# A change to a kernel

A Trainium2 kernel in Tile. Each change is traced through the code before it is run; then its result is given, and at the end why.

## The inputs

From the reference program:

~~~python
D_MODEL = 1024
BATCH = 1
SEQ = 512
DEPTH = 1
N_HEADS = 8
HEAD_DIM = 64
V_DIM = 2 * HEAD_DIM
QK_WIDTH = N_HEADS * 2 * HEAD_DIM
D_ATTN = N_HEADS * V_DIM
Q_BLOCK = 128
ROPE_THETA = 10000.0
D_RNN = D_MODEL
N_RNN_BLOCKS = 8
RNN_BLOCK = D_RNN // N_RNN_BLOCKS
CONV_WIDTH = 4
LRU_C = 8.0
D_FF = 4 * D_MODEL
N_BRANCH = 2
IN_COLS = 2 * D_RNN + 2 * QK_WIDTH + D_ATTN + N_BRANCH * D_MODEL
N_MOD = 6
NORM_EPS = 1e-6
kernel_name = "hybrid_rglru_diffattn_gated_block"
_first_inputs = setup_inputs
~~~

The reference program's inputs, by name, type and shape:

~~~text
x: float32 [1, 512, 1024]
c: float32 [1, 1024]
positions: int32 [1, 512]
w_ada: float32 [1, 1024, 6144]
b_ada: float32 [1, 6144]
w_in: float32 [1, 1024, 7168]
conv_w: float32 [1, 4, 1024]
conv_b: float32 [1, 1024]
rglru_wa: float32 [1, 8, 128, 128]
rglru_ba: float32 [1, 1024]
rglru_wx: float32 [1, 8, 128, 128]
rglru_bx: float32 [1, 1024]
rglru_lambda: float32 [1, 1024]
q_norm_gain: float32 [1, 64]
k_norm_gain: float32 [1, 64]
lambda_q1: float32 [1, 64]
lambda_k1: float32 [1, 64]
lambda_q2: float32 [1, 64]
lambda_k2: float32 [1, 64]
subln_gain: float32 [1, 128]
w_proj_rnn: float32 [1, 1024, 1024]
w_proj_attn: float32 [1, 1024, 1024]
w_out: float32 [1, 1024, 1024]
w_ff1: float32 [1, 1024, 4096]
w_ff2: float32 [1, 4096, 1024]
~~~

## The kernel

This version passes the check below.

~~~python
import math
import numpy as np
import concourse.bass as bass
import concourse.tile as tile
from concourse import mybir
from concourse.masks import make_identity, make_causal_mask
F32 = mybir.dt.float32
F32R = mybir.dt.float32r
BF16 = mybir.dt.bfloat16
I32 = mybir.dt.int32
AF = mybir.ActivationFunctionType
ALU = mybir.AluOpType
AX = mybir.AxisListType
P = 128
S = 512
D = 1024
KC = D // P
TB = S // P
NH = 8
EPS = 1e-6
LAM_INIT = 0.8 - 0.6 * math.exp(-0.3 * 0)
PLAN = ("g0/s0 s1/g1 g2/g3 s2/s3/q1 s4 g4 t1/s5 g5/s6 q2 s7 v1 g6/t2 p0/g7/p1 p2/p3/q3 p4/p5/p6/t3/"
        "p7/m0/m1 m2/m3/m4/m5/m6 m7")
UNITS = [4.25, 5.25, 6.0, 6.75, 5.75, 5.25, 1.75, 5.5]
STEPS = 14
OUT_AT = 2
QT0 = 1
ADA = (2, 4)
HP = 130
TABLES = 4
DV0, DV1 = (0,), (0,)
NWARM, NWARM2 = 2, 1
RSQRT_MAGIC = 0x5F3759DF
V_CW, V_CB, V_BA, V_BX, V_LAM, V_BADA, V_SUB = 0, 32, 40, 48, 56, 64, 112
N_VEC = 113
def build(tc, out, x, xT_in, c, pos, vecs, reps, ada, w_xr, w_xr7, w_qk, w_v, w_gr, w_gm, w_lru,
          w_pr, w_pa, w_out, w_ff1, w_ff2):
    nc = tc.nc
    from contextlib import ExitStack
    with ExitStack() as es:
        const = es.enter_context(tc.tile_pool(name="const", bufs=1))
        wpool = es.enter_context(tc.tile_pool(name="w", bufs=3))
        big = es.enter_context(tc.tile_pool(name="big", bufs=1))
        tmp = es.enter_context(tc.tile_pool(name="tmp", bufs=1))
        psum = es.enter_context(tc.tile_pool(name="ps", bufs=1, space=bass.MemoryType.PSUM))
        mix_es = ExitStack()
        mix = mix_es.enter_context(tc.tile_pool(name="mix", bufs=1))
        B_Q, B_Y, B_M, B_H, B_V, B_T, B_A, B_R = 12, 24, 8, 16, 8, 4, 6, 5
        def slot(tag, bufs, name, dt=F32):
            return (big if tag in "mh" else mix).tile([P, S], dt, name=name, tag=tag, bufs=bufs)
        def t_(name, dt=F32, tag="t"):
            return (tmp if tag == "t" else mix).tile([P, S], dt, name=name, tag=tag,
                                                     bufs=dict(t=B_T, a=B_A, r=B_R)[tag])
        def tiny(name, n, dt=F32):
            return tmp.tile([P, n], dt, name=name, tag=f"s{n}", bufs=4 if n >= 32 else 12)
        def bank(name, tag="mm", bufs=4, dt=F32):
            return psum.tile([P, S], dt, name=name, tag=tag, bufs=bufs)
        def rsqrt(dst, src, n, mul, eps, name):
            eng = nc.vector
            v = tiny(name + "v", n)
            eng.tensor_scalar(v, src, mul, eps, op0=ALU.mult, op1=ALU.add)
            y = tiny(name + "y0", n, I32)
            eng.tensor_scalar(y, v.bitcast(I32), -0.5, float(RSQRT_MAGIC), op0=ALU.mult, op1=ALU.add)
            y = y.bitcast(F32)
            for it in range(3):
                a = tiny(f"{name}a{it}", n)
                eng.tensor_tensor(a, y, y, op=ALU.mult)
                b = tiny(f"{name}b{it}", n)
                y2 = dst if it == 2 else tiny(f"{name}y{it + 1}", n)
                eng.scalar_tensor_tensor(b, a, -0.5, v, op0=ALU.mult, op1=ALU.mult)
                eng.scalar_tensor_tensor(y2, b, 1.5, y, op0=ALU.add, op1=ALU.mult)
                y = y2
        def after(later, earlier):
            tc.add_manual_dep(later.ins, earlier.ins.name,
                              mybir.DependencyInfo(mybir.DependencyClass.NoSync, mybir.DependencyReason.DATA),
                              reason="activation tables")
        def f32(t):
            return t.bitcast(F32)
        n_unit = [0]
        last_wh = [None]
        def load_w(src, n=1024):
            u = n_unit[0]
            n_unit[0] += 1
            w = wpool.tile([P, 1024], F32, name=f"w{u}", tag="w", bufs=3)
            nc.sync.dma_start(w[:, :n], src)
            wh = wpool.tile([P, 1024], F32R, name=f"wh{u}", tag="wh", bufs=2)
            wl = wpool.tile([P, 1024], F32R, name=f"wl{u}", tag="wl", bufs=2)
            with tc.high_priority(HP):
                i_w = nc.scalar.copy(wh[:, :n], w[:, :n])
                nc.vector.tensor_tensor(wl[:, :n], w[:, :n], f32(wh)[:, :n], op=ALU.subtract)
            last_wh[0] = i_w
            return wh, wl
        def mm3(ps, lh, ll, rh, rl, first, last, more=False):
            nc.tensor.matmul(ps, lh, rh, start=first, stop=False, skip_group_check=more)
            nc.tensor.matmul(ps, lh, rl, start=False, stop=False, skip_group_check=more)
            nc.tensor.matmul(ps, ll, rh, start=False, stop=last, skip_group_check=more)
        def project(src, act, name):
            wh, wl = load_w(src)
            ps = bank(name)
            for k in range(KC):
                c0 = slice(k * P, (k + 1) * P)
                mm3(ps, wh[:, c0], wl[:, c0], act[k][0], act[k][1], k == 0, k == KC - 1)
            return ps
        def split_l(dst, src, h):
            return nc.vector.tensor_tensor(dst, src, f32(h), op=ALU.subtract)
        c_sb = [t_(f"c_sb{i}") for i in range(2)]
        for i in range(2):
            nc.sync.dma_start(c_sb[i][0:1, :], c[:, i * S:(i + 1) * S])
        xt = [[slot("y", B_Y, f"x{i}_{j}") for j in range(2)] for i in range(TB)]
        for i in range(TB):
            for j in range(2):
                nc.sync.dma_start(xt[i][j], x[i][:, j * S:(j + 1) * S])
        vec = const.tile([P, N_VEC], F32, name="vec")
        nc.sync.dma_start(vec, vecs)
        ones = const.tile([P, P], F32, name="ones")
        nc.vector.memset(ones, 1.0)
        eps_t = const.tile([P, 1], F32, name="eps_t")
        nc.vector.memset(eps_t, EPS)
        ident = const.tile([P, P], F32, name="ident")
        make_identity(nc, ident)
        mask = const.tile([P, S], BF16, name="mask")
        nc.vector.memset(mask, 0.0)
        make_causal_mask(nc, mask[:, S - P:], 1e30)
        cb = const.tile([P, D], F32, name="cb")
        for i in range(2):
            pc = bank(f"pc{i}")
            nc.tensor.matmul(pc, ones[0:1, :], c_sb[i][0:1, :], start=True, stop=True)
            last_silu = nc.scalar.activation(cb[:, i * S:(i + 1) * S], pc, AF.Silu)
        warm = tiny("warm", 1)
        after(nc.scalar.activation(warm, eps_t, AF.Sqrt), last_silu)
        bada = const.tile([P, 48], F32, name="bada")
        nc.vector.tensor_copy(bada, vec[:, V_BADA:V_BADA + 48])
        for j in (1, 4):
            nc.vector.tensor_scalar(bada[:, j * 8:j * 8 + 8], vec[:, V_BADA + j * 8:V_BADA + j * 8 + 8],
                                    1.0, None, op0=ALU.add)
        mod = const.tile([P, 48], F32, name="mod")
        def ada_chunk(j, k):
            col = j * 8 + k
            w = wpool.tile([P, D], F32, name=f"ada{col}", tag="w", bufs=3)
            nc.sync.dma_start(w, ada[j, k])
            nc.vector.tensor_tensor_reduce(w, w, cb, 1.0, bada[:, col:col + 1], op0=ALU.mult,
                                           op1=ALU.add, accum_out=mod[:, col:col + 1])
        def ada_halves(j, k, prev=None):
            col = j * 8 + k
            start = bada[:, col:col + 1]
            for i in range(2):
                w = slot("q", B_Q, f"ada{col}_{i}")
                cols = slice(i * S, (i + 1) * S)
                nc.sync.dma_start(w, ada[j, k][:, cols])
                end = mod[:, col:col + 1] if i else tiny(f"adah{col}", 1)
                i_ = nc.vector.tensor_tensor_reduce(w, w, cb[:, cols], 1.0, start, op0=ALU.mult,
                                                    op1=ALU.add, accum_out=end)
                start = end
                if prev is not None:
                    after(i_, prev)
        def mcol(j, k):
            return mod[:, j * 8 + k:j * 8 + k + 1]
        ss = const.tile([P, TB], F32, name="ss")
        ssj = const.tile([P, TB, 2], F32, name="ssj")
        for i in range(TB):
            for j in range(2):
                if j == 0:
                    nc.scalar.activation(t_(f"sqx{i}_{j}"), xt[i][j], AF.Square, accum_out=ssj[:, i, j:j + 1])
                else:
                    nc.vector.tensor_tensor_reduce(t_(f"sqx{i}_{j}", tag="a"), xt[i][j], xt[i][j], 1.0, 0.0,
                                                   op0=ALU.mult, op1=ALU.add, accum_out=ssj[:, i, j:j + 1])
        ada_halves(1, 0)
        def warm_pe(i, prev=None):
            m = nc.tensor.matmul(bank(f"warm{i}", "o", 1), ones, xt[TB - 1][1], start=True, stop=True)
            if prev is not None:
                after(m, prev)
        for i in range(NWARM):
            warm_pe(i)
        nc.vector.tensor_tensor(ss, ssj[:, :, 0], ssj[:, :, 1], op=ALU.add)
        rs = const.tile([P, TB], F32, name="rs")
        rv, ry, ra = (tiny(f"rx{i}", TB) for i in range(3))
        nc.vector.tensor_scalar(rv, ss, 1.0 / D, EPS, op0=ALU.mult, op1=ALU.add)
        nc.scalar.activation(ry, ss, AF.Sqrt, bias=eps_t, scale=1.0 / D)
        nc.vector.reciprocal(ry, ry)
        nc.vector.tensor_tensor(ra, ry, ry, op=ALU.mult)
        nc.vector.scalar_tensor_tensor(ra, ra, -0.5, rv, op0=ALU.mult, op1=ALU.mult)
        nc.vector.scalar_tensor_tensor(rs, ra, 1.5, ry, op0=ALU.add, op1=ALU.mult)
        def bcast_cols(src, name, *where):
            dg = t_(name + "d")
            nc.vector.tensor_tensor(dg.rearrange("p (a b) -> p a b", b=P),
                                    ident[:, None, :].to_broadcast([P, TB, P]),
                                    src[:, :, None].to_broadcast([P, TB, P]), op=ALU.mult)
            pb = bank(name, *where)
            nc.tensor.matmul(pb, ones, dg, start=True, stop=True)
            return pb
        def scale_x(j, cols, dve, p_act=None):
            last = None
            for i in range(TB):
                t = xt[i][j][:, cols]
                if i in dve:
                    last = nc.vector.tensor_scalar(t, t, rs[:, i:i + 1], None, op0=ALU.mult)
                else:
                    i_ = nc.scalar.activation(t, t, AF.Copy, scale=rs[:, i:i + 1])
                    if p_act is not None:
                        after(i_, p_act)
            return last
        first_dve = scale_x(0, slice(0, P), (0, 2))
        ada_halves(0, 0, first_dve)
        NK = 7
        xr_ps = [bank(f"xr{n}", *(("mm", 4) if n < 4 else ("sc", 2) if n < 6 else ("o", 1))) for n in range(NK)]
        h = []
        tables_after, split0 = [], []
        def first_chunk(k):
            if k:
                ada_halves(1, k, split0[0])
                ada_halves(0, k)
            w = load_w(w_xr[k], NK * P)
            pt = bank(f"xT{k}", "tp", 1)
            for i in range(TB):
                tr = nc.tensor.transpose(pt[:, i * P:(i + 1) * P], xt[i][k // 4][:, (k % 4) * P:(k % 4 + 1) * P], ident)
            if k == 0:
                for i in range(NWARM2):
                    warm_pe(NWARM + i, tr)
            hh = slot("h", B_H, f"hh{k}", F32R)
            i_ = nc.scalar.activation(hh, pt, AF.Identity, bias=mcol(0, k), scale=mcol(1, k))
            if k:
                after(i_, last_wh[0])
            f = t_(f"hf{k}")
            i_h = nc.scalar.activation(f, pt, AF.Identity, bias=mcol(0, k), scale=mcol(1, k))
            hl = slot("h", B_H, f"hl{k}", F32R)
            i_l = split_l(hl, f, hh)
            tables_after.append(i_h)
            split0.append(i_l)
            h.append((hh, hl))
            if k < 2:
                if k == 0:
                    scale_x(0, slice(P, 2 * P), DV0, i_h)
                scale_x(k, slice(2 * P if k == 0 else 0, S), DV1, i_h)
            return w
        nxt = first_chunk(0)
        rep = mix.tile([P, 6, 64], F32, name="rep", tag="a", bufs=B_A)
        nc.sync.dma_start(rep, reps)
        pos_i = const.tile([P, TB], I32, name="pos_i")
        nc.sync.dma_start(pos_i, pos)
        for k in range(KC):
            wh, wl = nxt
            if k + 1 < KC:
                nxt = first_chunk(k + 1)
            for n in range(NK):
                c0 = slice(n * P, (n + 1) * P)
                mm3(xr_ps[n], wh[:, c0], wl[:, c0], *h[k], k == 0, k == KC - 1)
        def vtiny(name, n=8):
            return const.tile([P, n], F32, name=name)
        lamv = vec[:, V_LAM:V_LAM + 8]
        ab = vtiny("sp_ab")
        after(nc.scalar.activation(ab, lamv, AF.Abs), tables_after[TABLES])
        ex = vtiny("sp_ex")
        nc.scalar.activation(ex, ab, AF.Exp, scale=-1.0)
        den = vtiny("sp_den")
        nc.vector.tensor_scalar(den, ex, 2.0, None, op0=ALU.add)
        nc.vector.reciprocal(den, den)
        sv = vtiny("sp_s")
        nc.vector.tensor_tensor(sv, ex, den, op=ALU.mult)
        sq = vtiny("sp_sq")
        nc.vector.tensor_tensor(sq, sv, sv, op=ALU.mult)
        pl = vtiny("sp_p")
        nc.vector.tensor_scalar(pl, sq, 1.0 / 15, None, op0=ALU.mult)
        for d in (13, 11, 9, 7, 5, 3):
            nc.vector.scalar_tensor_tensor(pl, pl, 1.0 / d, sq, op0=ALU.add, op1=ALU.mult)
        nc.vector.scalar_tensor_tensor(pl, pl, 1.0, sv, op0=ALU.add, op1=ALU.mult)
        mx = vtiny("sp_mx")
        after(nc.vector.tensor_scalar(mx, lamv, -4.0, 0.0, op0=ALU.mult, op1=ALU.max), split0[TABLES])
        sp4 = vtiny("sp4")
        nc.vector.scalar_tensor_tensor(sp4, pl, 8.0, mx, op0=ALU.mult, op1=ALU.add)
        lam2 = const.tile([P, 2], F32, name="lam2")
        for i in range(2):
            lj = t_(f"lj{i}")[:, :64]
            i_ = nc.vector.tensor_tensor_reduce(lj, rep[:, 2 + 2 * i], rep[:, 3 + 2 * i], 1.0, 0.0,
                                                op0=ALU.mult, op1=ALU.add, accum_out=lam2[:, i:i + 1])
            after(i_, split0[TABLES])
        lame = const.tile([P, 2], F32, name="lame")
        nc.scalar.activation(lame, lam2, AF.Exp)
        nlam = const.tile([P, 1], F32, name="nlam")
        nc.vector.tensor_tensor(nlam, lame[:, 1:2], lame[:, 0:1], op=ALU.subtract)
        nc.vector.tensor_scalar(nlam, nlam, -LAM_INIT, None, op0=ALU.add)
        sg = const.tile([P, 1], F32, name="sg")
        i_ = nc.vector.tensor_scalar(sg, vec[:, V_SUB:V_SUB + 1], 1.0 - LAM_INIT, None, op0=ALU.mult)
        inv_freq = (np.float32(10000.0) ** (-np.arange(0, 64, 2, dtype=np.float32) / np.float32(64))).astype(np.float32)
        posf = const.tile([P, TB], F32, name="posf")
        after(nc.vector.tensor_copy(posf, pos_i), split0[TABLES])
        R = [P, TB, 32]
        def rtile(name):
            return mix.tile(R, F32, name=name, tag="a", bufs=B_A)
        fr = rtile("fr")
        for i in range(32):
            nc.gpsimd.memset(fr[:, :, i:i + 1], float(inv_freq[i]))
        ang = rtile("ang")
        nc.vector.tensor_tensor(ang, fr, posf[:, :, None].to_broadcast(R), op=ALU.mult)
        kk = rtile("kk")
        big_c = 12582912.0
        nc.vector.tensor_scalar(kk, ang, 1.0 / (2 * math.pi), big_c, op0=ALU.mult, op1=ALU.add)
        nc.vector.tensor_scalar(kk, kk, -big_c, None, op0=ALU.add)
        rest = 2 * math.pi
        r2 = lambda t: t.rearrange("p a b -> p (a b)")
        for i, bits in enumerate((5, 13, 21, 45)):
            part = round(rest * 2.0 ** bits) / 2.0 ** bits if i < 3 else rest
            rest -= part
            nc.vector.scalar_tensor_tensor(r2(ang), r2(kk), -part, r2(ang), op0=ALU.mult, op1=ALU.add)
        PI = 3.1415925
        nc.vector.tensor_scalar(ang, ang, PI, -PI, op0=ALU.min, op1=ALU.max)
        half_pi = const.tile([P, 1], F32, name="half_pi")
        nc.vector.memset(half_pi, math.pi / 2)
        sn = rtile("sn")
        nc.scalar.activation(sn, ang, AF.Sin)
        nc.scalar.activation(ang, ang, AF.Abs)
        cs = rtile("cs")
        nc.scalar.activation(cs, ang, AF.Sin, bias=half_pi, scale=-1.0)
        ct = const.tile([P, TB, 2, 64], F32, name="ct")
        st = const.tile([P, TB, 2, 64], F32, name="st")
        gq = rtile("gq").rearrange("p a b -> p (a b)").rearrange("p (a b) -> p a b", b=64)
        nc.vector.tensor_scalar(gq[:, 0], rep[:, 0], -0.125, None, op0=ALU.mult)
        nc.vector.tensor_copy(gq[:, 1], rep[:, 1])
        for m in range(2):
            for hf in range(2):
                g_own = gq[:, m, hf * 32:hf * 32 + 32][:, None, :].to_broadcast(R)
                g_oth = gq[:, m, 32 - hf * 32:64 - hf * 32][:, None, :].to_broadcast(R)
                nc.vector.tensor_tensor(ct[:, :, m, hf * 32:hf * 32 + 32], cs, g_own, op=ALU.mult)
                nc.vector.tensor_tensor(st[:, :, m, hf * 32:hf * 32 + 32], sn, g_oth, op=ALU.mult)
            nc.vector.tensor_scalar(st[:, :, m, 0:32], st[:, :, m, 0:32], -1.0, None, op0=ALU.mult)
        sp8 = vtiny("sp8")
        nc.vector.tensor_scalar(sp8, sp4, -2.0, None, op0=ALU.mult)
        def evac_xr(n, ps):
            t = slot("m", B_M, f"xrs{n}")
            nc.scalar.copy(t, ps)
            return t
        def lru_weights():
            wg = []
            for j in range(2):
                w = wpool.tile([P, 1024], F32, name=f"wg{j}", tag="w", bufs=3)
                nc.sync.dma_start(w, w_lru[j])
                halves = []
                for i in range(2):
                    wh = slot("v", B_V, f"wgh{j}_{i}", F32R)
                    wl = slot("v", B_V, f"wgl{j}_{i}", F32R)
                    nc.scalar.copy(wh, w[:, i * S:(i + 1) * S])
                    split_l(wl, w[:, i * S:(i + 1) * S], wh)
                    halves.append((wh, wl))
                wg.append(halves)
            return wg
        vcol = lambda base, n: vec[:, base + n:base + n + 1]
        def conv(n):
            cw = lambda j: vec[:, V_CW + n * 4 + j:V_CW + n * 4 + j + 1]
            xc = slot("y", B_Y, f"xc{n}")
            nc.scalar.activation(xc, xr[n], AF.Identity, bias=vcol(V_CB, n), scale=cw(3))
            for sft in (1, 2, 3):
                nc.vector.scalar_tensor_tensor(xc[:, sft:], xr[n][:, :S - sft], cw(3 - sft), xc[:, sft:],
                                               op0=ALU.mult, op1=ALU.add)
            return xc
        def gates(n, xc, prev):
            xh = t_(f"xch{n}", F32R)
            nc.scalar.copy(xh, xc)
            xl = t_(f"xcl{n}", F32R)
            split_l(xl, xc, xh)
            c0 = slice(n % 4 * P, (n % 4 + 1) * P)
            pg = [bank(f"pg{j}_{n}", "sc", 2) for j in range(2)]
            for j in range(2):
                mm3(pg[j], wg[j][n // 4][0][:, c0], wg[j][n // 4][1][:, c0], xh, xl, True, True)
            r = slot("y", B_Y, f"r{n}")
            after(nc.scalar.activation(r, pg[0], AF.Sigmoid, bias=vcol(V_BA, n)), prev)
            ig = t_(f"ig{n}", tag="a")
            after(nc.scalar.activation(ig, pg[1], AF.Sigmoid, bias=vcol(V_BX, n)), prev)
            nc.vector.tensor_tensor(xc, ig, xc, op=ALU.mult)
            th = slot("m", B_M, f"th{n}")
            last = nc.scalar.activation(th, r, AF.Tanh, scale=sp4[:, n:n + 1])
            return r, xc, th, last
        def lru_sqrt(n, u, th, prev):
            i = nc.scalar.activation(th, th, AF.Sqrt)
            after(i, prev)
            nc.vector.tensor_tensor(u, u, th, op=ALU.mult)
            return i
        def lru_scan(n, a, u, prev):
            after(nc.scalar.activation(a, a, AF.Exp, scale=sp8[:, n:n + 1]), prev)
            nc.vector.scalar_tensor_tensor(u, a, 1.0, u, op0=ALU.add, op1=ALU.mult)
            nc.vector.tensor_tensor_scan(u, a, u, 0.0, op0=ALU.mult, op1=ALU.add)
            return u
        def gelu_block(n):
            ps = project(w_gr[n], h, f"gr{n}")
            g = slot("y", B_Y, f"gel{n}")
            return g, nc.scalar.activation(g, ps, AF.Gelu_apprx_tanh)
        def y_rnn(n, hs, g):
            nc.vector.tensor_tensor(hs, hs, g, op=ALU.mult)
            yh = slot("y", B_Y, f"yh{n}", F32R)
            nc.scalar.copy(yh, hs)
            yl = slot("y", B_Y, f"yl{n}", F32R)
            split_l(yl, hs, yh)
            return yh, yl
        def run(gen):
            while True:
                try:
                    next(gen)
                except StopIteration as e:
                    return e.value
        def token_major(srcs, name):
            pss = [bank(f"{name}{t}") for t in range(TB)]
            for u in range(4):
                wh, wl = load_w(srcs[u])
                for t in range(TB):
                    tc0 = slice(t * P, (t + 1) * P)
                    for k2 in range(2):
                        k = 2 * u + k2
                        c0 = slice(k2 * S, (k2 + 1) * S)
                        mm3(pss[t], h[k][0][:, tc0], h[k][1][:, tc0], wh[:, c0], wl[:, c0],
                            k == 0, k == KC - 1)
                yield
            return pss
        def v_half(hf):
            pss = yield from token_major(w_v[hf], f"v{hf}_")
            vs = []
            for t in range(TB):
                v = slot("v", B_V, f"vs{hf}_{t}")
                nc.scalar.copy(v, pss[t])
                vs.append(v)
            return vs
        def qk_quarter(qt):
            pss = yield from token_major(w_qk[qt], f"qk{qt}_")
            s2 = tiny(f"qs{qt}", 32)
            rot = []
            v4 = lambda t: t.rearrange("p (m g d) -> p m g d", m=2, g=4)
            g8 = lambda t: t.rearrange("p (a b) -> p a b", b=64)
            for t in range(TB):
                raw = t_(f"raw{qt}_{t}", tag="r")
                nc.scalar.copy(raw, pss[t])
                rot.append(raw)
            for t in range(TB):
                raw = rot[t]
                sqt = t_(f"qsq{qt}_{t}", tag="r")
                nc.scalar.activation(sqt, raw, AF.Square)
                nc.vector.tensor_reduce(s2[:, t * 8:t * 8 + 8], g8(sqt), axis=AX.X, op=ALU.add)
                r4, s4 = v4(raw), v4(sqt)
                for hf in range(2):
                    a, b = slice(hf * 32, hf * 32 + 32), slice(32 - hf * 32, 64 - hf * 32)
                    nc.vector.tensor_tensor(s4[:, :, :, a], r4[:, :, :, b],
                                            st[:, t, :, None, a].to_broadcast([P, 2, 4, 32]), op=ALU.mult)
                nc.vector.tensor_tensor(r4, r4, ct[:, t, :, None, :].to_broadcast([P, 2, 4, 64]), op=ALU.mult)
                nc.vector.tensor_tensor(raw, raw, sqt, op=ALU.add)
            rq = tiny(f"rq{qt}", 32)
            rsqrt(rq, s2, 32, 1.0 / 64, EPS, f"rq{qt}")
            for t in range(TB):
                nc.vector.tensor_tensor(g8(rot[t]), g8(rot[t]),
                                        rq[:, t * 8:t * 8 + 8, None].to_broadcast([P, 8, 64]), op=ALU.mult)
            return rot
        def qk_transpose(qt, rot):
            res = []
            half = [slice(0, 64), slice(64, 128)]
            for j in (0, 2, 1, 3):
                pt = bank(f"qT{qt}_{j}", "tp", 1)
                for t in range(TB):
                    nc.tensor.transpose(pt[:, t * P:(t + 1) * P], rot[t][:, j * P:(j + 1) * P], ident)
                th = t_(f"qh{qt}_{j}", F32R)
                nc.scalar.copy(th, pt)
                tl = t_(f"ql{qt}_{j}", F32R)
                split_l(tl, pt, th)
                for m in range(2):
                    if j < 2:
                        st_ = slot("q", B_Q, f"qs{qt}_{j}_{m}", F32R)
                        nc.sync.dma_start(f32(st_)[half[0]], f32(th)[half[m]])
                        nc.sync.dma_start(f32(st_)[half[1]], f32(tl)[half[m]])
                        res.append(st_)
                    else:
                        pair = []
                        for x_, nm_ in ((th, "kh"), (tl, "kl")):
                            st_ = slot("q", B_Q, f"{nm_}{qt}_{j}_{m}", F32R)
                            nc.sync.dma_start(f32(st_)[half[0]], f32(x_)[half[m]])
                            nc.sync.dma_start(f32(st_)[half[1]], f32(x_)[half[m]])
                            pair.append(st_)
                        res.append(pair)
            return [((res[0], res[1]), (res[2], res[3])), ((res[4], res[5]), (res[6], res[7]))]
        def att(name, dt=F32):
            return t_(name, dt, "a")
        def softmax_step(hd, q, k, i, rr):
            n = (i + 1) * P
            nn = max(n, 256)
            qc = slice(i * P, (i + 1) * P)
            sums = tiny(f"sm{hd}_{i}", 2)
            es_ = []
            ps = [bank(f"sc{hd}_{i}_{m}", "sc", 2) for m in range(2)]
            for m in range(2):
                for r in range(2):
                    nc.tensor.matmul(ps[m][:, :nn], q[m][:, qc], k[m][r][:, :nn], start=r == 0, stop=r == 1)
            for m in range(2):
                nm = tiny(f"nm{hd}_{i}_{m}", 1)
                e = att(f"e{hd}_{i}_{m}")
                nc.vector.tensor_tensor_reduce(e[:, :n], ps[m][:, :n], mask[:, S - n:], 1.0, 1e30,
                                               op0=ALU.add, op1=ALU.min, accum_out=nm)
                nc.scalar.activation(e[:, :n], e[:, :n], AF.Exp, bias=nm, scale=-1.0,
                                     accum_out=sums[:, m:m + 1])
                es_.append(e)
            rc = rr[:, 2 * i:2 * i + 2]
            nc.vector.reciprocal(rc, sums)
            cc = tiny(f"cc{hd}_{i}", 1)
            nc.vector.scalar_tensor_tensor(cc, sums[:, 0:1], nlam, rc[:, 1:2], op0=ALU.mult, op1=ALU.mult)
            nc.vector.scalar_tensor_tensor(es_[0][:, :n], es_[1][:, :n], cc, es_[0][:, :n],
                                           op0=ALU.mult, op1=ALU.add)
            return es_[0]
        def weights_t(hd, a, i):
            n = (i + 1) * P
            pt = bank(f"aT{hd}_{i}", "tp", 1)
            for j in range(i + 1):
                nc.tensor.transpose(pt[:, j * P:(j + 1) * P], a[:, j * P:(j + 1) * P], ident)
            aT = att(f"aTs{hd}_{i}")
            if i % 2:
                nc.scalar.copy(aT[:, :n], pt[:, :n])
            else:
                nc.vector.tensor_copy(aT[:, :n], pt[:, :n])
            return aT
        def value_step(aT, i, v, vc, po):
            n = (i + 1) * P
            for j in range(i + 1):
                nc.tensor.matmul(po[:, i * P:n], aT[:, j * P:(j + 1) * P], v[j][:, vc * P:(vc + 1) * P],
                                 start=(j == 0), stop=(j == i))
        def head_norm(hd, po, rr):
            o1 = t_(f"o1{hd}")
            os_ = tiny(f"os{hd}", 4)
            nc.scalar.copy(o1, po)
            osq = t_(f"osq{hd}")
            for t in range(TB):
                nc.scalar.activation(osq[:, t * P:(t + 1) * P], o1[:, t * P:(t + 1) * P], AF.Square,
                                     accum_out=os_[:, t:t + 1])
            r0 = rr[:, 0:8:2]
            o2 = tiny(f"o2{hd}", 4)
            nc.vector.tensor_tensor(o2, r0, r0, op=ALU.mult)
            nc.vector.tensor_tensor(o2, o2, os_, op=ALU.mult)
            orr = tiny(f"or{hd}", 4)
            rsqrt(orr, o2, 4, 1.0 / P, EPS, f"or{hd}")
            nc.vector.tensor_tensor(orr, orr, r0, op=ALU.mult)
            o3 = lambda t: t.rearrange("p (a b) -> p a b", b=P)
            nc.vector.tensor_tensor(o3(o1), o3(o1), orr[:, :, None].to_broadcast([P, TB, P]), op=ALU.mult)
            return o1
        def head_out(hd, o1):
            pt = bank(f"yT{hd}", "tp", 1)
            for t in range(TB):
                nc.tensor.transpose(pt[:, t * P:(t + 1) * P], o1[:, t * P:(t + 1) * P], ident)
            yh = slot("y", B_Y, f"yah{hd}", F32R)
            nc.scalar.activation(yh, pt, AF.Copy, scale=sg)
            yl = slot("y", B_Y, f"yal{hd}", F32R)
            nc.vector.scalar_tensor_tensor(yl, pt, sg, f32(yh), op0=ALU.mult, op1=ALU.subtract)
            return yh, yl
        xr = [evac_xr(n, xr_ps[n]) for n in range(NK)]
        xr.append(evac_xr(NK, project(w_xr7, h, "xr7")))
        wg = lru_weights()
        qk0 = run(qk_quarter(0))
        gel, xcs = [], []
        for n in range(KC):
            gel.append(gelu_block(n))
            xcs.append(conv(n))
        lg = []
        gv = v_half(0)
        for n in range(KC):
            if n % 2 == 0:
                next(gv)
            lg.append(gates(n, xcs[n], gel[-1][1]))
            if n == QT0:
                qk0 = qk_transpose(0, qk0)
        v0 = run(gv)
        sqs = [lru_sqrt(n, lg[n][1], lg[n][2], lg[-1][3]) for n in range(KC)]
        y_att = [None] * NH
        th0, m0, th1 = [], [], []
        qks, vs = {0: qk0}, {0: v0}
        yr = []
        def gate(n, th):
            ps = project(w_gm[n], h, f"gm{n}")
            nc.scalar.activation(th, ps, AF.Tanh, scale=0.5)
            return th
        def gate0(n):
            th0.append(gate(n, slot("m", B_M, f"m0_{n}")))
        def proj_rnn(n):
            pp = project(w_pr[n], yr, f"pr{n}")
            nc.vector.scalar_tensor_tensor(th0[n], th0[n], 1.0, pp, op0=ALU.add, op1=ALU.mult)
            m0.append(th0[n])
        def fill():
            rot = {}
            for group in PLAN.split("/"):
                for op in group.split():
                    o, n = op[0], int(op[1:])
                    if o == "g":
                        gate0(n)
                    elif o == "s":
                        hs = lru_scan(n, lg[n][0], lg[n][1], sqs[-1])
                        yr.append(y_rnn(n, hs, gel[n][0]))
                    elif o == "q":
                        rot[n] = yield from qk_quarter(n)
                    elif o == "t":
                        qks[n] = qk_transpose(n, rot.pop(n))
                    elif o == "v":
                        vs[n] = yield from v_half(n)
                    elif o == "p":
                        proj_rnn(n)
                        ada_chunk(ADA[0], n)
                    elif o == "m":
                        th1.append(gate(KC + n, slot("y", B_Y, f"thg{KC + n}")))
                        ada_chunk(ADA[1], n)
                if o not in "qv":
                    yield
        def heads():
            todo, out_ = [], None
            for hd in range(NH):
                while hd // 2 not in qks or hd // 4 not in vs:
                    yield "need"
                q, k = qks[hd // 2][hd % 2]
                rr = tiny(f"rr{hd}", 8)
                po = None
                for i in range(TB):
                    a = softmax_step(hd, q, k, i, rr)
                    yield hd
                    if i == 0:
                        po = bank(f"po{hd}", "o", 1)
                    if i == OUT_AT and out_ is not None:
                        y_att[hd - 1] = head_out(hd - 1, out_)
                    for d in todo:
                        d()
                        yield hd
                    aT = []
                    todo = [lambda hd=hd, a=a, i=i, aT=aT: aT.append(weights_t(hd, a, i)),
                            lambda i=i, aT=aT, hd=hd, po=po: value_step(aT[0], i, vs[hd // 4], hd % 4, po)]
                for d in todo:
                    d()
                    yield hd
                todo = []
                out_ = head_norm(hd, po, rr)
                yield hd
            y_att[NH - 1] = head_out(NH - 1, out_)
        fl = fill()
        cost = 0.0
        for hd in heads():
            if hd == "need":
                next(fl, None)
                continue
            cost += UNITS[hd] / STEPS
            while cost > 0:
                next(fl, None)
                cost -= 1.0
        for _ in fl:
            pass
        mg = []
        for n in range(KC):
            pp = project(w_pa[n], y_att, f"pa{n}")
            ada_chunk(3, n)
            th = t_(f"mg{n}")
            nc.vector.scalar_tensor_tensor(th, th1[n], 1.0, pp, op0=ALU.add, op1=ALU.mult)
            nc.vector.tensor_tensor(th, th, m0[n], op=ALU.add)
            mh = slot("y", B_Y, f"mh{n}", F32R)
            nc.scalar.copy(mh, th)
            ml = slot("q", B_Q, f"ml{n}", F32R)
            split_l(ml, th, mh)
            mg.append((mh, ml))
        g1h = const.tile([P, 8], F32, name="g1h")
        nc.vector.tensor_scalar(g1h, mod[:, 16:24], 0.5, None, op0=ALU.mult)
        x1, hu = [], []
        acc = t_("acc", tag="a")
        for n in range(KC):
            po = project(w_out[n], mg, f"wo{n}")
            xo = t_(f"xo{n}", tag="r")
            nc.sync.dma_start(xo, xT_in[n])
            t = slot("m", B_M, f"x1_{n}")
            nc.vector.scalar_tensor_tensor(t, po, g1h[:, n:n + 1], xo, op0=ALU.mult, op1=ALU.add)
            x1.append(t)
            if n == 0:
                nc.scalar.activation(acc, t, AF.Square)
            else:
                s = t_(f"sq1_{n}")
                nc.scalar.activation(s, t, AF.Square)
                nc.vector.tensor_tensor(acc, acc, s, op=ALU.add)
            uh = slot("y", B_Y, f"huh{n}", F32R)
            nc.scalar.activation(uh, t, AF.Copy, scale=mcol(4, n))
            ul = slot("y", B_Y, f"hul{n}", F32R)
            nc.vector.scalar_tensor_tensor(ul, t, mcol(4, n), f32(uh), op0=ALU.mult, op1=ALU.subtract)
            hu.append((uh, ul))
        shf = const.tile([P, 8, 2], F32R, name="shf")
        nc.vector.tensor_copy(shf[:, :, 0:1], mod[:, 24:32, None])
        nc.vector.tensor_tensor(shf[:, :, 1:2], mod[:, 24:32, None], f32(shf)[:, :, 0:1], op=ALU.subtract)
        pss = bank("ss2", "tp", 1)
        for t in range(TB):
            nc.tensor.matmul(pss[:, 2 * t:2 * t + 2], acc[:, t * P:(t + 1) * P], ones[:, 0:2], start=True, stop=True)
        rs2 = tiny("rs2", 4)
        rsqrt(rs2, pss[:, 0:2 * TB:2], 4, 1.0 / D, EPS, "r2")
        rb2p = bcast_cols(rs2, "rb2", "sc", 2)
        rb2 = t_("rb2s")
        nc.scalar.copy(rb2, rb2p)
        NU = 2
        early = []
        pcs = bank("shift2w", "o", 1)
        for n in range(NU):
            wh, wl = load_w(w_ff1[0, n])
            ps = bank(f"f1e{n}")
            for k in range(KC):
                c0 = slice(k * P, (k + 1) * P)
                mm3(ps, wh[:, c0], wl[:, c0], hu[k][0], hu[k][1], k == 0, k == KC - 1)
            for k in range(KC):
                c0 = slice(k * P, (k + 1) * P)
                nc.tensor.matmul(pcs[:, 2 * n:2 * n + 2], wh[:, c0], shf[:, k], start=k == 0, stop=False)
                nc.tensor.matmul(pcs[:, 2 * n:2 * n + 2], wl[:, c0], shf[:, k], start=False, stop=k == KC - 1)
            early.append(ps)
        shw = const.tile([P, NU], F32, name="shw")
        nc.vector.tensor_reduce(shw, pcs[:, :2 * NU].rearrange("p (a b) -> p a b", b=2), axis=AX.X, op=ALU.add)
        h2 = []
        for k in range(KC):
            t = t_(f"h2f{k}")
            nc.vector.scalar_tensor_tensor(t, x1[k], mcol(4, k), rb2p, op0=ALU.mult, op1=ALU.mult)
            hh = slot("h", B_H, f"h2h{k}", F32R)
            nc.scalar.activation(hh, t, AF.Identity, bias=mcol(3, k))
            hl = slot("h", B_H, f"h2l{k}", F32R)
            nc.vector.scalar_tensor_tensor(hl, t, mcol(3, k), f32(hh), op0=ALU.add, op1=ALU.subtract)
            h2.append((hh, hl))
        mix_es.close()
        ff = es.enter_context(tc.tile_pool(name="ff", bufs=1))
        C = [[[ff.tile([P, S], F32, name=f"C{r}{c}{t}", tag="c", bufs=8) for t in range(2)]
              for c in range(2)] for r in range(2)]
        H2 = S // 2
        def hidden_relu(qd, n, dst):
            if qd == 0 and n < NU:
                nc.vector.tensor_tensor(dst, early[n], rb2, op=ALU.mult)
                nc.scalar.activation(dst, dst, AF.Relu, bias=shw[:, n:n + 1])
            else:
                ps = project(w_ff1[qd, n], h2, f"f1_{qd}_{n}")
                nc.scalar.activation(dst, ps, AF.Relu)
        def hidden(qd, ahead):
            raw = [ff.tile([P, 4, S], F32, name=f"r2_{qd}_{c}", tag="raw", bufs=2) for c in range(2)]
            for n in range(KC):
                rl = raw[n // 4][:, n % 4, :]
                if n < len(ahead):
                    nc.scalar.activation(rl, ahead[n], AF.Square)
                else:
                    hidden_relu(qd, n, rl)
                    nc.scalar.activation(rl, rl, AF.Square)
            return raw
        def out_product(qd, raw, beside):
            A = [[raw[k][:, :, r * H2:(r + 1) * H2] for k in range(2)] for r in range(2)]
            B = {}
            def get_b(k, c):
                if (k, c) not in B:
                    B[k, c] = []
                    for hf in range(2):
                        b = ff.tile([P, 4, 2 * P], F32, name=f"b{qd}_{k}{c}{hf}", tag="b", bufs=8)
                        k0 = (4 * k + 2 * hf) * P
                        nc.sync.dma_start(b, w_ff2[qd, 4 * c:4 * c + 4, :, k0:k0 + 2 * P].rearrange("n p f -> p n f"))
                        B[k, c].append(b)
                return B[k, c]
            def split_a(src, name, parts=1):
                ah = ff.tile([P, 4, H2], F32R, name=f"{name}h{qd}", tag="ah", bufs=3)
                al = ff.tile([P, 4, H2], F32R, name=f"{name}l{qd}", tag="al", bufs=3)
                for i in range(parts):
                    q = slice(i * 4 // parts, (i + 1) * 4 // parts)
                    nc.scalar.copy(ah[:, q], src[:, q])
                    split_l(al[:, q], src[:, q], ah[:, q])
                return ah, al
            def split_b(b, name, odd):
                v = b.rearrange("p n (k f) -> p k n f", f=P)
                if odd:
                    wh = wpool.tile([P, 1024], F32R, name=f"{name}h", tag="wh", bufs=2)
                    wl = wpool.tile([P, 1024], F32R, name=f"{name}l", tag="wl", bufs=2)
                else:
                    wh = ff.tile([P, 1024], F32R, name=f"{name}h", tag="bh", bufs=2)
                    wl = ff.tile([P, 1024], F32R, name=f"{name}l", tag="bl", bufs=2)
                v4 = lambda t: t.rearrange("p (k n f) -> p k n f", k=2, f=P)
                with tc.high_priority(HP):
                    nc.scalar.copy(v4(wh), v)
                    nc.vector.tensor_tensor(v4(wl), v, f32(v4(wh)), op=ALU.subtract)
                flat = lambda t: t.rearrange("p (k f) -> p k f", k=2)
                return flat(wh), flat(wl)
            seen = set()
            def add_c(r, c, ps, sign):
                for t in range(2):
                    dst = C[r][c][t]
                    if qd == 0 and (r, c, t) not in seen:
                        seen.add((r, c, t))
                        nc.scalar.activation(dst, ps[t], AF.Copy, scale=float(sign))
                    else:
                        nc.vector.tensor_tensor(dst, dst, ps[t], op=ALU.add if sign > 0 else ALU.subtract)
            def product(name, a, bs, ps, first):
                fs = [split_b(b, f"{name}_{qd}_{i}", i) for i, b in enumerate(bs)]
                for hf in range(2):
                    for t in range(2):
                        for kk in range(2):
                            k = 2 * hf + kk
                            ts = slice(t * P, (t + 1) * P)
                            mm3(ps[t], a[0][:, k, ts], a[1][:, k, ts], fs[hf][0][:, kk], fs[hf][1][:, kk],
                                first and k == 0, k == 3, not first)
            def last_product(a, bs):
                fs = [split_b(b, f"pl_{i}", i) for i, b in enumerate(bs)]
                for n in range(4):
                    ps = bank(f"pl{n}")[:, :H2]
                    fc = slice(n * P, (n + 1) * P)
                    for k in range(4):
                        wh, wl = (w[:, k % 2, fc] for w in fs[k // 2])
                        mm3(ps, wh, wl, a[0][:, k], a[1][:, k], k == 0, k == 3)
                    cols = slice(H2, S)
                    nc.vector.scalar_tensor_tensor(x1[n][:, cols], ps, mcol(5, n), x1[n][:, cols],
                                                   op0=ALU.mult, op1=ALU.add)
                    nc.sync.dma_start(out[n][:, cols], x1[n][:, cols])
            def sums(dsts, srcs):
                with tc.high_priority(HP):
                    for d, s_ in zip(dsts, srcs):
                        nc.vector.tensor_tensor(d, d, s_, op=ALU.add)
            X = [bank(f"X{qd}_{t}", "sc", 2) for t in range(2)]
            b11 = get_b(0, 0)
            product("p1", split_a(A[0][0], "a11", 2), b11, X, True)
            sx = ff.tile([P, 4, H2], F32, name=f"sx{qd}", tag="sx", bufs=1)
            with tc.high_priority(HP):
                for i in range(2):
                    q = slice(2 * i, 2 * i + 2)
                    nc.vector.tensor_tensor(sx[:, q], A[1][0][:, q], A[1][1][:, q], op=ALU.subtract)
                s1 = split_a(sx, "s1", 2)
            add_c(0, 0, X, 1)
            def second():
                a12 = split_a(A[0][1], "a12", 2)
                Y = [bank(f"Y{qd}_{t}") for t in range(2)]
                product("p2", a12, get_b(1, 0), Y, True)
                add_c(0, 0, Y, 1)
            if qd == 3:
                second()
            b12 = get_b(0, 1)
            sums(b11, b12)
            Z = [bank(f"Z{qd}_{t}") for t in range(2)]
            product("p5", s1, b11, Z, True)
            beside()
            with tc.high_priority(HP):
                nc.vector.tensor_tensor(sx, sx, A[0][0], op=ALU.subtract)
                s2 = split_a(sx, "s2")
            add_c(1, 1, Z, 1)
            b22 = get_b(1, 1)
            sums(b11, b22)
            product("p6", s2, b11, X, False)
            beside()
            with tc.high_priority(HP):
                nc.vector.tensor_tensor(sx, sx, A[0][1], op=ALU.add)
                s4 = split_a(sx, "s4")
            add_c(0, 1, X, -1)
            product("p3", s4, b22, Z, False)
            nc.vector.tensor_tensor(A[0][0], A[0][0], A[1][0], op=ALU.subtract)
            s3 = split_a(A[0][0], "s3")
            add_c(0, 1, Z, 1)
            sums(b12, b22)
            product("p7", s3, b12, X, False)
            add_c(1, 1, X, -1)
            if qd < 3:
                second()
            a22 = split_a(A[1][1], "a22")
            sums(b11, get_b(1, 0))
            if qd < 3:
                product("p4", a22, b11, X, False)
                add_c(1, 0, X, 1)
                return
            add_c(1, 0, X, 1)
            for n in range(4):
                finish(n, 0, 2)
            for n in range(4):
                finish(n, 2, 4, False)
            for n in range(4, KC):
                finish(n, 0, 4)
            last_product(a22, b11)
        n_fin = [0]
        def finish(n, t0, t1, store=True):
            pt = bank(f"cT{n}_{t0}", *(("tp", 1), ("o", 1))[n_fin[0] % 2])
            n_fin[0] += 1
            for t in range(t0, t1):
                nc.tensor.transpose(pt[:, t * P:(t + 1) * P], C[t // 2][n // 4][t % 2][:, n % 4 * P:(n % 4 + 1) * P],
                                    ident)
            cols = slice(t0 * P, t1 * P)
            nc.vector.scalar_tensor_tensor(x1[n][:, cols], pt[:, cols], mcol(5, n), x1[n][:, cols],
                                           op0=ALU.mult, op1=ALU.add)
            if store:
                nc.sync.dma_start(out[n][:, cols], x1[n][:, cols])
        ahead = []
        for qd in range(4):
            raw = hidden(qd, ahead)
            if qd == 0:
                for n in range(KC):
                    ada_chunk(5, n)
            ahead = []
            def beside():
                if qd < 3:
                    ahead.append(t_(f"ahead{qd + 1}_{len(ahead)}"))
                    hidden_relu(qd + 1, len(ahead) - 1, ahead[-1])
            beside()
            out_product(qd, raw, beside)
def layout(inputs):
    f = {k: np.asarray(v) for k, v in inputs.items()}
    con = np.ascontiguousarray
    def blocks(w):
        kk, nn = w.shape
        return con(w.reshape(kk // P, P, nn // P, P).transpose(2, 1, 0, 3)).reshape(nn // P, P, kk)
    def rows2(w):
        return con(w.reshape(4, 2, P, S).transpose(0, 2, 1, 3)).reshape(4, P, 2 * S)
    w_in = f["w_in"][0]
    xr, gr, q, k, v = (w_in[:, i * D:(i + 1) * D] for i in range(5))
    gm = w_in[:, 5 * D:7 * D]
    feat = lambda a: a.reshape(-1, P).T
    vecs = np.concatenate([
        f["conv_w"][0].reshape(4, KC, P).transpose(2, 1, 0).reshape(P, 32),
        feat(f["conv_b"][0]), feat(f["rglru_ba"][0]), feat(f["rglru_bx"][0]), feat(f["rglru_lambda"][0]),
        feat(f["b_ada"][0]), f["subln_gain"][0][:, None]], axis=1)
    reps = np.stack([f[n][0] for n in ("q_norm_gain", "k_norm_gain", "lambda_q1", "lambda_k1",
                                       "lambda_q2", "lambda_k2")])
    lru = lambda w: w[0].transpose(1, 0, 2).reshape(P, D)
    ff2 = f["w_ff2"][0]
    return {
        "x": con(f["x"].reshape(TB, P, D)),
        "xT_in": con(f["x"][0].T).reshape(KC, P, S),
        "c": con(f["c"]),
        "pos": con(f["positions"].reshape(TB, P).T),
        "vecs": con(vecs),
        "reps": con(np.broadcast_to(reps, (P, 6, 64))),
        "ada": con(f["w_ada"][0].T).reshape(6, KC, P, D),
        "w_xr": con(xr[:, :7 * P]).reshape(KC, P, 7 * P),
        "w_xr7": blocks(xr[:, 7 * P:])[0],
        "w_qk": np.stack([rows2(np.concatenate([q[:, t * 256:t * 256 + 256], k[:, t * 256:t * 256 + 256]], axis=1))
                          for t in range(4)]),
        "w_v": np.stack([rows2(v[:, t * S:(t + 1) * S]) for t in range(2)]),
        "w_gr": blocks(gr),
        "w_gm": blocks(gm),
        "w_lru": np.stack([lru(f["rglru_wa"]), lru(f["rglru_wx"])]),
        "w_pr": blocks(f["w_proj_rnn"][0]),
        "w_pa": blocks(f["w_proj_attn"][0]),
        "w_out": blocks(f["w_out"][0]),
        "w_ff1": blocks(f["w_ff1"][0]).reshape(4, KC, P, D),
        "w_ff2": np.stack([blocks(ff2[t * D:(t + 1) * D]) for t in range(4)]),
    }
def kernel(**inputs):
    import concourse.bacc as bacc
    from concourse.bass_utils import run_bass_kernel_spmd
    nc = bacc.Bacc("TRN2", target_bir_lowering=False, num_devices=1)
    arrays, args = {}, {}
    for name, a in layout(inputs).items():
        arrays[f"in_{name}"] = a
        args[name] = nc.dram_tensor(f"in_{name}", a.shape, mybir.dt.from_np(a.dtype), kind="ExternalInput").ap()
    out = nc.dram_tensor("out_dram", (KC, P, S), F32, kind="ExternalOutput").ap()
    with tile.TileContext(nc) as tc:
        build(tc, out, **args)
    r = run_bass_kernel_spmd(nc, [arrays], core_ids=[0])
    y = np.asarray(r.results[0]["out_dram"])
    return np.ascontiguousarray(y.reshape(D, S).T).reshape(1, S, D)
~~~

## The check

Each version is built for the chip and then run in the instruction-level simulator with its race detector on. The run must end, and the outputs must be finite and agree with the reference within bounds. A version can fail by a data race, a semaphore race, a deadlock, NaN or inf, wrong values, a read of memory that it has not written, or a refusal by the build. The simulator fills memory that was never written with NaN and refuses most reads of bytes that still belong to an earlier tile. Tile gives a tile its slot at its first write; tiles of one tag take their slots in the order in which the code first writes them, while other ready work may be reordered; a deadlock over slots is found when the kernel is built. The race detector takes semaphore waits and drains, with what follows from them, as order. Queue order serves between TensorE's matmuls and transposes, except in the row-tile case below; on another engine it does not order a compute instruction's write after an earlier compute instruction's read, whatever the distance. It also counts as data races, when nothing orders them, two engines on one PSUM bank and 32-partition quadrant, reads included; two matmuls from different row tiles of one tiling mode into one bank and quadrant; and two Pool instructions in which different Q7 cores both read or both write the same 16 partitions, the cores being counted from each operand's start partition. A wait on an engine's compute instruction covers its earlier compute instructions. Most reads of SBUF or PSUM bytes last written under another tensor's name are refused, padding included.

## Change 1, to the kernel above

~~~diff
--- before.py
+++ after.py
@@ -451,9 +451,10 @@
                 pt = bank(f"qT{qt}_{j}", "tp", 1)
                 for t in range(TB):
                     nc.tensor.transpose(pt[:, t * P:(t + 1) * P], rot[t][:, j * P:(j + 1) * P], ident)
-                th = t_(f"qh{qt}_{j}", F32R)
+                tag = "t" if qt else "a"
+                th = t_(f"qh{qt}_{j}", F32R, tag)
                 nc.scalar.copy(th, pt)
-                tl = t_(f"ql{qt}_{j}", F32R)
+                tl = t_(f"ql{qt}_{j}", F32R, tag)
                 split_l(tl, pt, th)
                 for m in range(2):
                     if j < 2:
@@ -543,17 +544,27 @@
         xr = [evac_xr(n, xr_ps[n]) for n in range(NK)]
         xr.append(evac_xr(NK, project(w_xr7, h, "xr7")))
         wg = lru_weights()
-        qk0 = run(qk_quarter(0))
+        qk0 = qk_quarter(0)
+        for n in range(4):
+            next(qk0)
+            for i in range(2):
+                ada_halves(ADA[0], 2 * n + i)
+        qk0 = run(qk0)
         gel, xcs = [], []
         for n in range(KC):
             gel.append(gelu_block(n))
             xcs.append(conv(n))
+            if n >= 4:
+                ada_halves(ADA[1], n - 4)
         lg = []
         gv = v_half(0)
         for n in range(KC):
             if n % 2 == 0:
                 next(gv)
             lg.append(gates(n, xcs[n], gel[-1][1]))
+            if n == 0:
+                for i in range(4, KC):
+                    ada_halves(ADA[1], i)
             if n == QT0:
                 qk0 = qk_transpose(0, qk0)
         v0 = run(gv)
@@ -590,10 +601,8 @@
                         vs[n] = yield from v_half(n)
                     elif o == "p":
                         proj_rnn(n)
-                        ada_chunk(ADA[0], n)
                     elif o == "m":
                         th1.append(gate(KC + n, slot("y", B_Y, f"thg{KC + n}")))
-                        ada_chunk(ADA[1], n)
                 if o not in "qv":
                     yield
         def heads():
~~~

### Trace

1. Hunks in order.
- `qk_transpose`: for `qt == 0`, `th` and `tl` move from tag "t" (pool `tmp`, 4 slots) to tag "a" (pool `mix`, 6 slots). For other `qt` they stay in "t".
- `qk0`: the generator is stepped four times by hand, with `ada_halves(2, 0..7)` between steps, then `run(qk0)`. Tags "q" (12 slots) and "s1" (12 slots) and `mod` columns 16..23 are touched.
- gelu loop: `ada_halves(4, 0..3)` at n = 4..7, `mod` columns 32..35.
- gates loop, n == 0: `ada_halves(4, 4..7)`, `mod` columns 36..39.
- `fill`: the two `ada_chunk` calls (tag "w", columns 16..23 and 32..39) go.

2. Are all 16 columns still written once? ADA is (2, 4). In the first loop `2 * n + i` for n = 0 gives 0, 1; n = 2 gives 4, 5; n = 3 gives 6, 7. For j = 4, `n - 4` gives 0..3 and `range(4, KC)` gives 4..7. So columns 16..23 and 32..39 are complete. Their readers are `mod[:, 16:24]` in `g1h` and `mcol(4, n)`, both after the heads in program order. `fill` supplied nothing else to `mod`; 24..31 and 40..47 keep `ada_chunk(3, n)` and `ada_chunk(5, n)`.

3. Does the arithmetic match `ada_chunk`? `ada_halves` takes the first half with `start = bada[:, col:col + 1]` into `tiny(f"adah{col}", 1)`, then the second with that tiny as start into `mod`. The sum is bias plus both halves. `bada` for j = 4 already carries the added 1.0 from `for j in (1, 4)`. The `i` in the callers is a separate variable from the one inside `ada_halves`. Only fp32 summation order changes.

4. Does the hand-stepped generator end properly? `qk_quarter` delegates to `token_major`, which yields once after each of u = 0..3. Four `next` calls reach the fourth yield. `run(qk0)` then resumes: `token_major` returns `pss`, the rest of `qk_quarter` has no yield, and `StopIteration` hands back `rot`. `qk0` is therefore the list that `qk_transpose(0, qk0)` expects.

5. Tag "q": the new tiles are ada16_0 to ada23_1 (16 tiles), then ada32.. to ada39.. (16). They have 12 slots. Each is written by a DMA and last accessed by its own reduce, before the next one is created. The 13th, ada22_0, can take the slot of ada16_0, released after its reduce. The last 8 are made at gates n == 0; `qk_transpose(0)` comes at n == QT0 = 1. It makes 2 + 2 tiles for j = 0, 1 and 4 + 4 for j = 2, 3, which is 12. All ada tiles have finished their accesses earlier in program order, so these 12 get every slot once the reduces retire. Had an ada tile come after those 12, it would wait for head 1's scores, but none does.

6. Can the reduces themselves stall? A reduce needs its DMA, `cb`, `bada` and, for the first half, an s1 slot. The s1 tile is held only until the second half's reduce; that half's `w` is next in the "q" order after the first's. So at most one adah waits for a "q" tile not yet placed, out of 12 slots. `nm` and `cc` of the heads use s1 later in the code. This chain waits on no PSUM bank and no activation of the gates or the heads. It closes without a cycle.

7. Tag "a": at the gates the order becomes ig0, ig1, qh0_0, ql0_0, qh0_2, ql0_2, qh0_1, ql0_1, qh0_3, ql0_3, ig2, and so on. There are six slots. `ig` is last read by `nc.vector.tensor_tensor(xc, ig, xc, ...)`; each qh/ql by the DMAs of its own j. The seventh and eighth tiles here (ql0_1 and its predecessor qh... counted from ig0) reuse ig0 and ig1, already consumed. Earlier users (the `sqx` tiles of j = 1, `rep`, `fr`, `ang`, `kk`, `sn`, `cs`, `gq`) have their last accesses before the gates. In program order a slot is always free at each first write.

8. Correction to the count in step 7: ig0, ig1, qh0_0, ql0_0, qh0_2, ql0_2 fill six; the seventh is qh0_1 and the eighth ql0_1. The conclusion is unchanged.

9. Does the new coupling between ig2 and the q/k copies make a hold-and-wait loop? ig2 waits for the qh/ql slots. Those wait for the "tp" bank, for `rot` (complete, held in tag "r"), and for the DMAs into "q" tiles, which wait for the ada reduces. Meanwhile pg1_2 holds an "sc" bank and xh/xl hold "t" slots until their matmuls. None of the transposes, copies or DMAs asks for "sc" or "t": the old tag "t" is no longer theirs for `qt == 0`. The "tp" tenants before are the xT chunks, long read; those after (aT, yT, later qT, `ss2`, cT) come later in order. No loop forms.

10. `after` edges: `ada_halves` is called with `prev=None`, so no new edge. `gates` waits on `gel[-1][1]`, all eight made earlier. No edge points backwards.

11. Is the data of `th` and `tl` legal in the "a" tile? `t_` makes `[P, S]` for either tag, F32R has the 4-byte size, and "a" belongs to `mix`, which closes only after `h2`. The ACT copy and DVE subtract fill all 512 columns and 128 partitions before the DMAs read `half[m]`. No unwritten or foreign bytes are read. ACT and DVE read the same PSUM bank for `pt`, but the split also reads `th`, so the copy is ordered first.

12. Races: the in-place reduce has tracked tiles as operands, SBUF on all sides and starting at partition 0. A reused "q" slot is rewritten by DMA only after the release that depends on the reduce. Partition moves stay in DMAs. Tile supplies these waits.

13. Builder matters: names `ada16_0`, `adah16` and so on are new, since the earlier halves used j = 0 and 1 (columns 0..15), and `ada_chunk` now uses only j = 3 and 5. No tag or slot count grows, so space is unchanged. Fewer tiles pass through tag "w", which only shortens that order.

14. Weighing: the riskiest new access is the "q" rotation of 32 extra tiles ahead of the 12 long-lived q/k tiles, with qh/ql moved among the `ig` tiles. It is closed by `if n == 0` placing the last halves before `if n == QT0`, and by each reduce being its tile's last access. No fault was found; the forecast is that it passes, with a small residue for the scheduler's slot order.

Verdict before the run: it passes the check (chance of passing: 90 in 100).

### Result

The version passed the check. It also gave the right result on a Trainium2 chip.

## Why change 1 passed

A near version deadlocked:

~~~text
DeadlockException: Deadlock detected!
Tile ada36_0_1523 (needed by I-1524, InstDMACopy from kernel.py::149) is waiting for a slot of tag 'q' of pool 'mix' (bufs=12); all of that tag's slots are held by kh0_2_0_1445, kh0_2_1_1451, kh0_3_0_1481, kh0_3_1_1487, kl0_2_0_1448, kl0_2_1_1454, kl0_3_0_1484, kl0_3_1_1490, qs0_0_0_1430, qs0_0_1_1433, qs0_1_0_1466, qs0_1_1_1469.
Tile sc0_1_0_1804 (needed by I-1806, InstMatmult from kernel.py::485) is waiting for a slot of tag 'sc' of pool 'ps' (bufs=2); all of that tag's slots are held by sc0_0_0_1751, sc0_0_1_1752.
[cut]
~~~

From that version to this one:

~~~diff
--- before.py
+++ after.py
@@ -555,4 +555,6 @@
             gel.append(gelu_block(n))
             xcs.append(conv(n))
+            if n >= 4:
+                ada_halves(ADA[1], n - 4)
         lg = []
         gv = v_half(0)
@@ -560,8 +562,8 @@
             if n % 2 == 0:
                 next(gv)
-            if n < 4:
-                for i in range(2):
-                    ada_halves(ADA[1], 2 * n + i)
             lg.append(gates(n, xcs[n], gel[-1][1]))
+            if n == 0:
+                for i in range(4, KC):
+                    ada_halves(ADA[1], i)
             if n == QT0:
                 qk0 = qk_transpose(0, qk0)
~~~

The weak place is tag "q": 12 slots, shared by the 32 short-lived `ada_halves` tiles that the change adds and the 12 tiles of `qk_transpose(0, qk0)`, which keep their slots until the scores of heads 0 and 1 have read them. In this version `if n == 0:` creates `ada_halves(ADA[1], 4..7)` before `if n == QT0:`, and `if n >= 4:` creates columns 32..35 earlier still. No ada tile of tag "q" follows the 12.

The near version ran `2 * n + i` for n < 4. At n = 2 that is `ada36_0`, after the transpose at n = 1. Its message shows `ada36_0` waiting for "q" with all 12 slots held by `qs0_*`, `kh0_*` and `kl0_*`, and `sc0_1_0` waiting for the two banks of `sc0_0_0` and `sc0_0_1`.

The link between them is cut from the message. Likely it is tag "s1": `adah36` precedes `nm0_0_0` in the code, and tiles of one tag are first written in code order (a stated rule of Tile). `adah36` cannot be written without `ada36_0`; `nm0_0_0` then cannot be written, so head 0's reduce never reads its "sc" banks, its scores stop, and no "q" slot is freed.

The simulator run and the chip run both passed.

The trace in hindsight. Step 5 decided it: all ada tiles of tag "q" precede the 12 long-lived q/k tiles, and one placed after them would have to wait on the heads.

Step 5 has one false detail: "it would wait for head 1's scores". Head 0 owns six of the 12 tiles (`res[0]` to `res[3]`: two `qs` and two k pairs), so the first late tile would wait for head 0's scores.

Step 6 named the other half, that `nm` and `cc` use s1 later, but did not join it to step 5's condition; that is the likely closing edge of the near version's cycle.

The pass settles the doubts of steps 7 and 9 about `ig` and qh/ql sharing tag "a". No step rested on left-out lines.

To carry over. When short-lived prefetch tiles move into a slot tag shared with long-lived operands, check that they precede those operands in code order, and whether another shared tag, such as a small accumulator's, makes the operands' consumers wait for the prefetch.
